# A change to a kernel

A Trainium2 kernel in raw Bass. Each change is traced through the code before it is run; then its result is given, and at the end why.

## The inputs

From the reference program:

~~~python
D_MODEL = 1024
BATCH = 1
SEQ = 256
DEPTH = 2
CHUNK = 64
HEAD_DIM = 64
ATT_HEADS = 8
ATT_KV_HEADS = 2
ATT_GROUP = ATT_HEADS // ATT_KV_HEADS
WINDOW = 128
WIN_CHUNKS = WINDOW // CHUNK
RET_HEADS = 4
RET_QK_DIM = 64
RET_V_DIM = 128
D_ATT = ATT_HEADS * HEAD_DIM
D_KV = ATT_KV_HEADS * HEAD_DIM
D_RQK = RET_HEADS * RET_QK_DIM
D_RET = RET_HEADS * RET_V_DIM
D_MIX = D_ATT + D_RET
D_IN = D_ATT + 2 * D_KV + 2 * D_RQK + 2 * D_RET
SPLIT_POINTS = [D_ATT, D_ATT + D_KV, D_ATT + 2 * D_KV, D_ATT + 2 * D_KV + D_RQK,
                D_ATT + 2 * D_KV + 2 * D_RQK, D_ATT + 2 * D_KV + 2 * D_RQK + D_RET]
N_BUCKETS = 32
MAX_DISTANCE = 128
D_FF = 2816
N_EXPERTS = 8
TOP_K = 2
N_DENSE = (DEPTH + 1) // 2
N_MOE = DEPTH // 2
EPS = 1e-6
NEG = -1e30
kernel_name = "hybrid_swa_sink_retention_moe_block"
f32 = jnp.float32
_drawn_inputs = setup_inputs
def setup_inputs(seed: int = 0) -> dict:
    key = jax.random.key(seed)
    ks = jax.random.split(key, 16)
    nrm = lambda k, shape, scale: jax.random.normal(k, shape, f32) * scale
    return {
        "x": nrm(ks[0], (BATCH, SEQ, D_MODEL), 1.0),
        "ln_mix": 1.0 + nrm(ks[1], (DEPTH, D_MODEL), 0.02),
        "w_in": nrm(ks[2], (DEPTH, D_MODEL, D_IN), D_MODEL ** -0.5),
        "w_out": nrm(ks[3], (DEPTH, D_MIX, D_MODEL), D_MIX ** -0.5),
        "rel_bias_table": nrm(ks[4], (N_BUCKETS, ATT_HEADS), 0.5),
        "sinks": nrm(ks[5], (DEPTH, ATT_HEADS), 1.0),
        "ln_ffn": 1.0 + nrm(ks[6], (DEPTH, D_MODEL), 0.02),
        "ffn_w_gate": nrm(ks[7], (N_DENSE, D_MODEL, D_FF), D_MODEL ** -0.5),
        "ffn_w_up": nrm(ks[8], (N_DENSE, D_MODEL, D_FF), D_MODEL ** -0.5),
        "ffn_w_down": nrm(ks[9], (N_DENSE, D_FF, D_MODEL), D_FF ** -0.5),
        "router_w": nrm(ks[10], (N_MOE, D_MODEL, N_EXPERTS), D_MODEL ** -0.5),
        "exp_w_gate": nrm(ks[11], (N_MOE, N_EXPERTS, D_MODEL, D_FF), D_MODEL ** -0.5),
        "exp_w_up": nrm(ks[12], (N_MOE, N_EXPERTS, D_MODEL, D_FF), D_MODEL ** -0.5),
        "exp_w_down": nrm(ks[13], (N_MOE, N_EXPERTS, D_FF, D_MODEL), D_FF ** -0.5),
        "ln_final": 1.0 + nrm(ks[14], (D_MODEL,), 0.02),
    }
def setup_inputs(seed=0):
    import zlib
    import numpy as np
    out = dict(_drawn_inputs(seed))
    spreads = {}
    factors = {'sinks': 3.158, 'ln_final': 2.878}
    for name, (base, spread) in spreads.items():
        noise = np.random.default_rng([zlib.crc32(name.encode()), seed]).standard_normal(out[name].shape)
        drawn = base * np.exp(spread * noise) if base else spread * noise
        out[name] = __import__('jax').numpy.asarray(drawn.astype(out[name].dtype))
    for name, factor in factors.items():
        out[name] = (out[name] * factor).astype(out[name].dtype)
    return out
~~~

## The kernel

This version passes the check below. Parts that the changes do not touch are left out, as marked.

~~~python
from contextlib import ExitStack
import numpy as np
import concourse.bass as bass
from concourse import mybir
F32 = mybir.dt.float32
F32R = mybir.dt.float32r
I32 = mybir.dt.int32
ALU = mybir.AluOpType
ACT = mybir.ActivationFunctionType
AX = mybir.AxisListType.X
P = 128
SEQ, D_MODEL, DEPTH = 256, 1024, 2
TT = SEQ // P
DK = D_MODEL // P
CHUNK, HEAD_DIM = 64, 64
NCH = SEQ // CHUNK
ATT_HEADS, KV_HEADS = 8, 2
PAIRS = ATT_HEADS // 2
RET_HEADS, RET_V = 4, 128
D_ATT = ATT_HEADS * HEAD_DIM
D_IN = 2304
COL_K, COL_V = 512, 640
COL_RQ, COL_RV, COL_RG = 768, 1280, 1792
N_BUCKETS, MAX_DISTANCE = 32, 128
D_FF = 2816
N_EXPERTS = 8
EPS = 1e-6
NEG = -1e30
REL = 192
UNIT = 2048
PIECE = UNIT // 2
RING = 11
HIGHS, LOWS = 6, 3
IN_N = 256
IN_UNITS = D_IN // IN_N
OUT_UNITS = DK // 2
FC = 256
NJ = D_FF // FC
FT = D_FF // P
GU_UNITS = 2 * NJ
DOWN_UNITS = FT // 2
FFN_UNITS = GU_UNITS + DOWN_UNITS
FFN_PIECES = 2 * FFN_UNITS
GU_PIECES = 2 * GU_UNITS
MIX_UNITS = IN_UNITS + OUT_UNITS
MIX_PIECES = 2 * MIX_UNITS
FRONT_UNITS = 2 * MIX_UNITS + FFN_UNITS
FRONT_PIECES = 2 * FRONT_UNITS
IN_PIECES = 2 * IN_UNITS
PROB_TURN, RET_TURN, ATT_OUT, RET_OUT, YR_TURN = 12, 13, 14, 17, 20
RET_SCORE = {15: (0, 1), 16: (2, 3)}
SPREAD_BANKS = (4, 5, 2, 3)
C_ID, C_IOTA, C_TRI, C_ONE, C_DEC = 0, 128, 256, 384, 512
C_COS = C_DEC + RET_HEADS * 256
C_SIN = C_COS + TT * 64
C_RANK = C_SIN + TT * 64
C_FOLD = C_RANK + TT * N_EXPERTS
C_ALL = C_FOLD + N_EXPERTS
CHOSEN = 1000.0
def by_pool(p):
    return p % 4 == 3
def lows(p, first=0):
    if p < first:
        done = [-sum(by_pool(q) == b for q in range(p + 1, first)) for b in (False, True)]
    else:
        done = [sum(by_pool(q) == b for q in range(first, p + 1)) for b in (False, True)]
    return done
def constants():
# ... lines 69 to 74 left out
    c[0:2 * N_EXPERTS, C_FOLD:C_FOLD + N_EXPERTS] = np.tile(np.eye(N_EXPERTS), (2, 1))
# ... lines 76 to 82 left out
    sign = np.tile([-1.0, 1.0], 32)
# ... lines 84 to 89 left out
def bucket_rows():
    rel = np.arange(REL) - 127
    half = N_BUCKETS // 2
    exact = half // 2
    dist = np.abs(rel)
    ratio = np.log(np.maximum(dist, 1).astype(np.float32) / np.float32(exact)).astype(np.float32)
    large = exact + (ratio / np.float32(np.log(MAX_DISTANCE / exact)) * np.float32(half - exact)).astype(np.int32)
    bucket = np.where(rel > 0, half, 0) + np.where(dist < exact, dist, np.minimum(large, half - 1))
    return (np.arange(N_BUCKETS)[:, None] == bucket[None, :]).astype(np.float32)
class Chain:
    def __init__(self, eng, sem):
        self.eng, self.sem, self.n = eng, sem, 0
    def __call__(self, ins):
        self.n += 1
        ins.then_inc(self.sem, 1)
        self.eng.wait_ge(self.sem, self.n)
    def also(self, ins):
        self.n += 1
        ins.then_inc(self.sem, 1)
def trunk(nc, x, ln_mix, w_in, w_out, rel_bias_table, sinks, ln_ffn, ffn_w_gate, ffn_w_up, ffn_w_down,
          router_w, exp_w_gate, exp_w_up, exp_w_down, ln_final, consts, buckets, out):
    with ExitStack() as ctx:
        def sb(name, shape, dt=F32):
            return ctx.enter_context(nc.sbuf_tensor(name, shape, dt))
        def sem(name):
            return ctx.enter_context(nc.semaphore(name))
# ... lines 116 to 118 left out
        x_sb = sb("x_sb", [P, TT, D_MODEL])
        aT_hi = sb("aT_hi", [P, DK, SEQ], F32R)
        aT_lo = sb("aT_lo", [P, DK, SEQ], F32R)
# ... lines 122 to 124 left out
        rstd = sb("rstd", [P, 3, 2])
# ... lines 126 to 147 left out
        def at(name, offset, shape, dt=F32):
            return nc.alloc_sbuf_tensor_at(name, shape, dt, offset=base_of + offset)
        y = at("y", 0, [P, TT, D_MODEL])
        xg_hi = at("xg_hi", 0, [P, TT, D_MODEL], F32R)
        xg = at("xg", 18432, [P, TT, D_MODEL])
# ... lines 153 to 175 left out
        gain = at("gain", 43008, [P, D_MODEL])
# ... lines 177 to 182 left out
        pick = at("pick", 32768, [P, TT, P], F32R)
# ... lines 184 to 186 left out
        psum = ctx.enter_context(nc.psum_tensor("psum", [P, 8, 512], F32))
        def bank(b):
            return psum[:, b, :]
        def turned(n, k):
            b = ((0, 1, 4, 5) if n == 2 else (0, 1, 2, 3))[k // 2]
            return psum[:, b, (k % 2) * SEQ:(k % 2 + 1) * SEQ]
        def gain_of(n, k):
            col = ((n % 2) * DEPTH + n // 2) * DK + k
            return gain_col[:, col:col + 1]
        def proj_bank(layer, u, t):
            return 4 + (2 * u + t + 2 * layer) % 4
        def xg_lo(t, k):
            return (aT_hi, aT_lo)[t][:, k, P:2 * P]
# ... lines 200 to 203 left out
        skew = nc.dram_tensor("skew", [ATT_HEADS, 64, REL], F32, kind="Internal").ap()
# ... lines 205 to 211 left out
        gain_landed, rw_landed = sem("gain_landed"), sem("rw_landed")
# ... lines 213 to 215 left out
        xg_made, xg_hi_made, xg_lo_made, router_done, lgT_out = (
            sem("xg_made"), sem("xg_hi_made"), sem("xg_lo_made"), sem("router_done"), sem("lgT_out"))
        squared, var_made, root_made = sem("squared"), sem("var_made"), sem("root_made")
        rstd_made = sem("rstd_made")
        h_turned, h_hi, h_lo = sem("h_turned"), sem("h_hi"), sem("h_lo")
# ... lines 221 to 230 left out
        x_added = sem("x_added")
# ... lines 232 to 237 left out
        picked, gathered, g_hi, g_lo = sem("picked"), sem("gathered"), sem("g_hi"), sem("g_lo")
        pick_turned, put_ready = sem("pick_turned"), sem("put_ready")
        put_cleared = sem("put_cleared")
        oe_hi_made, oe_lo_made, spread = sem("oe_hi_made"), sem("oe_lo_made"), sem("spread")
        banks_cleared, rstd_e_made = sem("banks_cleared"), sem("rstd_e_made")
        out_made, out_written = sem("out_made"), sem("out_written")
        vec_links, pool_links = sem("vec_links"), sem("pool_links")
        front = []
        for layer in range(DEPTH):
# ... lines 247 to 251 left out
        def landed_by(kind):
            return 32 if kind == "gu" else 16
# ... lines 254 to 264 left out
        def wait_lows(eng, p, lead=(0, 0), first=0):
            b = by_pool(p)
            eng.wait_ge((lo_vec, lo_pool)[b], lead[b] + lows(p, first)[b])
        assert FRONT_PIECES % 4 == FFN_PIECES % 4 and FFN_UNITS % RING == 0
        assert FFN_PIECES % HIGHS == 0 and FFN_PIECES % LOWS == 0
        def high_slot(p):
            return w_hi[:, (p - FRONT_PIECES) % HIGHS, :]
        def low_slot(p):
            return w_lo[:, (p - FRONT_PIECES) % LOWS, :]
        def raw_piece(slot, half):
            return raw[:, slot, half * PIECE:(half + 1) * PIECE]
        def high_part(act, p):
            if p >= FRONT_PIECES:
                return
            if p % 2 == 0:
                act.wait_ge(raw_landed[(p // 2) % RING], front_landed[p // 2])
            if p >= HIGHS:
                act.wait_ge(piece_used, p - HIGHS + 1)
            nc.scalar.activation(high_slot(p), raw_piece((p // 2) % RING, p % 2), ACT.Copy).then_inc(hi_made, 1)
        def low_part(eng, p, pool):
            if p >= FRONT_PIECES or by_pool(p) != pool:
                return
            eng.wait_ge(hi_made, p + 1)
            if p >= LOWS:
                eng.wait_ge(piece_used, p - LOWS + 1)
            eng.tensor_tensor(low_slot(p), raw_piece((p // 2) % RING, p % 2),
                              high_slot(p).bitcast(F32), ALU.subtract).then_inc((lo_vec, lo_pool)[pool], 1)
        def high_part_e(act, i, q):
            if q >= FFN_PIECES:
                return
            slot = e_slot[q // 2]
            if q % 2 == 0:
                act.wait_ge(raw_landed[slot], e_total[slot] * i + (front_total[slot] + e_landed[q // 2]))
            act.wait_ge(piece_used, FFN_PIECES * i + (FRONT_PIECES + q - HIGHS + 1))
            nc.scalar.activation(w_hi[:, q % HIGHS, :], raw_piece(slot, q % 2), ACT.Copy).then_inc(hi_made, 1)
        def low_part_e(eng, i, q, pool):
            if q >= FFN_PIECES or by_pool(q) != pool:
                return
            eng.wait_ge(hi_made, FFN_PIECES * i + (FRONT_PIECES + q + 1))
            eng.wait_ge(piece_used, FFN_PIECES * i + (FRONT_PIECES + q - LOWS + 1))
            eng.tensor_tensor(w_lo[:, q % LOWS, :], raw_piece(e_slot[q // 2], q % 2),
                              w_hi[:, q % HIGHS, :].bitcast(F32), ALU.subtract).then_inc((lo_vec, lo_pool)[pool], 1)
        block = ctx.enter_context(nc.Block())
        @block.sync
        def _(sp):
            def load(kind, slot, u, gate, up, down):
                if kind == "gu":
                    j, half = u // 2, u % 2
                    dst = raw[:, slot, :].rearrange("p (k g n) -> p k g n", k=4, g=2)
                    for g, w in enumerate((gate, up)):
                        src = w[half * 4 * P:(half + 1) * 4 * P, j * FC:(j + 1) * FC]
                        sp.dma_start(dst[:, :, g, :], src.rearrange("(k p) n -> p k n", p=P)).then_inc(raw_landed[slot], 16)
                else:
                    dst = raw[:, slot, :].rearrange("p (k n) -> p k n", k=2)
                    src = down[u * 2 * P:(u + 1) * 2 * P, :]
                    sp.dma_start(dst, src.rearrange("(k p) n -> p k n", p=P)).then_inc(raw_landed[slot], 16)
            def load_x(h):
                cols = slice(512 * h, 512 * (h + 1))
                sp.dma_start(x_sb[:, :, cols], x[0, :, cols].rearrange("(t p) d -> p t d", p=P)).then_inc(x_landed[h], 16)
# ... lines 324 to 350 left out
            def load_expert(i, e):
                for m in range(FFN_UNITS):
                    slot = e_slot[m]
                    freed = []
                    for half in range(2):
                        q = 2 * (m - RING) + half
                        b = by_pool(q % FFN_PIECES)
                        if q >= 0:
                            rel = lows(q)[b]
                        else:
                            rel = lows(FFN_PIECES + q, FFN_PIECES)[b]
                        freed.append(((lo_vec, lo_pool)[b], sp.to_reg(lows_e[b] * i + (lows_front[b] + rel))))
                    for s, value in freed:
                        sp.wait_ge(s, value)
                    if m < GU_UNITS:
                        j, hf = m // 2, m % 2
                        dst = raw[:, slot, :].rearrange("p (k g n) -> p k g n", k=4, g=2)
                        for g, w in enumerate((exp_w_gate, exp_w_up)):
                            src = w[0, bass.ds(e, 1), hf * 4 * P:(hf + 1) * 4 * P, j * FC:(j + 1) * FC]
                            sp.dma_start(dst[:, :, g, :], src.rearrange("e (k p) n -> p (e k) n", p=P)).then_inc(raw_landed[slot], 16)
                    else:
                        u = m - GU_UNITS
                        dst = raw[:, slot, :].rearrange("p (k n) -> p k n", k=2)
                        src = exp_w_down[0, bass.ds(e, 1), u * 2 * P:(u + 1) * 2 * P, :]
                        sp.dma_start(dst, src.rearrange("e (k p) n -> p (e k) n", p=P)).then_inc(raw_landed[slot], 16)
            with sp.Fori(0, N_EXPERTS) as i:
                load_expert(i, i)
            sp.wait_ge(route_ready, 1)
            n = sp.value_load(passes_i[0:1, 0:1], min_val=1, max_val=2)
            with sp.If(n > 1):
                with sp.Fori(N_EXPERTS, 2 * N_EXPERTS) as i:
                    load_expert(i, i - N_EXPERTS)
            with sp.Else():
                pass
            for t in range(TT):
                sp.wait_ge(out_made, t + 1)
                sp.dma_start(out[0, t * P:(t + 1) * P, :], y[:, t, :]).then_inc(out_written, 16)
            sp.wait_ge(out_written, 16 * TT)
        @block.gpsimd
        def _(pool):
            pool.dma_start(sink_all[:], sinks.rearrange("l h -> (l h)").partition_broadcast(P)).then_inc(sinks_landed, 16)
# ... lines 392 to 435 left out
            pool.wait_ge(gain_landed, 16)
            pool.wait_ge(x_added, 12)
            for t in range(TT):
                pool.tensor_tensor(xg[:, t, :], x_sb[:, t, :], gain[:], ALU.mult).then_inc(xg_made, 1)
            pool.wait_ge(router_done, 1)
            for t in range(TT):
                pool.wait_ge(xg_hi_made, t + 1)
                pool.tensor_tensor((aT_hi, aT_lo)[t][:, :, P:2 * P], xg[:, t, :].rearrange("p (k d) -> p k d", d=P),
                                   xg_hi[:, t, :].bitcast(F32).rearrange("p (k d) -> p k d", d=P), ALU.subtract).then_inc(xg_lo_made, 1)
            pool.wait_ge(xg_made, TT)
            pool.dma_start(gain[:], ln_final.partition_broadcast(P)).then_inc(gain_landed, 16)
            pool.wait_ge(route_ready, 1)
            n = pool.value_load(passes_i[0:1, 0:1], min_val=1, max_val=2)
            with pool.Fori(0, n * N_EXPERTS) as i:
                for q in range(FFN_PIECES):
                    low_part_e(pool, i, q, True)
        @block.scalar
        def _(act):
            high = lambda p: high_part(act, p)
            act.dma_start(cst[:, 0:P], consts[:, 0:P]).then_inc(i_landed, 16)
            act.dma_start(gain_rows[2 * DK:4 * DK, :], ln_ffn.rearrange("l (k d) -> (l k) d", d=P)).then_inc(g_landed, 16)
            act.dma_start(bucket_sb[:], buckets).then_inc(t_landed, 16)
            def norm_squares(n):
                if n == 0:
                    for h in range(2):
                        act.wait_ge(x_landed[h], 16)
                elif n < 4:
                    act.wait_ge(x_added, 4 * n)
                for t in range(TT):
                    nc.scalar.activation(squares[:, t, :], x_sb[:, t, :], ACT.Square,
                                         accum_out=ssum[:, t:t + 1]).then_inc(squared, 1)
            def norm_root(n):
                act.wait_ge(var_made, n + 1)
                nc.scalar.activation(rstd[:, 1, :], rstd[:, 0, :], ACT.Sqrt).then_inc(root_made, 1)
            def turned_high(n, tiles=range(DK)):
                for k in tiles:
                    if k % 2 == 0:
                        act.wait_ge(h_turned, 4 * n + k // 2 + 1)
                    nc.scalar.activation(aT_hi[:, k, :], turned(n, k), ACT.Copy, scale=gain_of(n, k)).then_inc(h_hi, 1)
# ... lines 475 to 563 left out
                def dense_high(j):
                    act.wait_ge(hid_turned, j + 1)
                    nc.scalar.activation(hdT_hi[:, 2 * j:2 * j + 2, :], bank(4 + j % 2).rearrange("p (k t) -> p k t", k=2),
                                         ACT.Copy).then_inc(hidT_hi, 1)
# ... lines 568 to 584 left out
            for t in range(TT):
                act.wait_ge(xg_made, t + 1)
                nc.scalar.activation(xg_hi[:, t, :], xg[:, t, :], ACT.Copy).then_inc(xg_hi_made, 1)
            act.wait_ge(gap_made, 1)
            nc.scalar.activation(rc[4][:], rc[3][:], ACT.Exp).then_inc(e2_made, 1)
            act.wait_ge(route_ready, 1)
            n_pass = act.value_load(passes_i[0:1, 0:1], min_val=1, max_val=2)
            def gather_high(i):
                act.wait_ge(gathered, i + 1)
                for b in range(2):
                    ins = nc.scalar.activation(aT_hi[:, 4 * b:4 * b + 4, 0:P], bank(2 + b).rearrange("p (k t) -> p k t", k=4), ACT.Copy)
                    ins.then_inc(g_hi, 1)
            def output_high(i):
                act.wait_ge(piece_used, FFN_PIECES * i + FRONT_PIECES)
                for b in range(2):
                    nc.scalar.activation(oe_hi[:, 512 * b:512 * (b + 1)], bank(6 + b), ACT.Copy).then_inc(oe_hi_made, 1)
            with act.Fori(0, n_pass * N_EXPERTS) as i:
                nc.scalar.activation(table_first[:], ssum[:, 0:1], ACT.Silu)
                for q in range(HIGHS):
                    if q == 2:
                        gather_high(i)
                    if q == HIGHS - 1:
                        act.wait_ge(banks_cleared, 1)
                        output_high(i)
                    high_part_e(act, i, q)
                for q in range(FFN_PIECES):
                    j = q // 4
                    if q < GU_PIECES and q % 4 == 3:
# ... lines 613 to 615 left out
                        if j >= 2:
                            act.wait_ge(e_turned, NJ * i + (j - 1))
                        nc.scalar.activation(hid_e[:, j % 2, :], psum[:, j % 2, 0:FC], ACT.Silu, scale=rstd_e[:]).then_inc(e_gate, 1)
                    if q % 4 == 1 and 1 <= j <= NJ:
                        act.wait_ge(e_turned, NJ * i + j)
                        nc.scalar.activation(heT_hi[:, 2 * (j - 1):2 * j, :], psum[:, 4 + (j - 1) % 2, 0:256].rearrange("p (k t) -> p k t", k=2),
                                             ACT.Copy).then_inc(e_hi, 1)
                    if q == 9:
                        act.wait_ge(pick_turned, i + 1)
                        nc.scalar.activation(put[:], psum[:, 2, 0:TT * P], ACT.Copy).then_inc(put_ready, 1)
                    high_part_e(act, i, q + HIGHS)
            output_high(n_pass * N_EXPERTS)
            nc.scalar.activation(table_first[:], rstd[:, 0, 0:1], ACT.Sqrt)
            for t in range(TT):
                act.wait_ge(x_added, n_pass * (4 * N_EXPERTS) + (16 + 2 * (t - 1)))
                nc.scalar.activation(squares[:, t, :], x_sb[:, t, :], ACT.Square, accum_out=ssum[:, t:t + 1]).then_inc(squared, 1)
            for t in range(TT):
                act.wait_ge(var_made, 5 + t)
                nc.scalar.activation(rstd[:, 1, t:t + 1], rstd[:, 0, t:t + 1], ACT.Sqrt).then_inc(root_made, 1)
        @block.vector
        def _(dve):
            link = Chain(dve, vec_links)
            low = lambda p: low_part(dve, p, False)
            def factor(var, root, scratch, fac):
                link(dve.reciprocal(fac, root))
                link(dve.tensor_tensor(scratch, fac, fac, ALU.mult))
                link(dve.tensor_tensor(scratch, scratch, var, ALU.mult))
                link(dve.tensor_scalar(scratch, scratch, -0.5, 1.5, ALU.mult, ALU.add))
                return dve.tensor_tensor(fac, fac, scratch, ALU.mult)
            def norm_var(n):
                dve.wait_ge(squared, TT * (n + 1))
                dve.tensor_scalar(rstd[:, 0, :], ssum[:], 1.0 / D_MODEL, EPS, ALU.mult, ALU.add).then_inc(var_made, 1)
            def norm_factor(n):
                dve.wait_ge(root_made, n + 1)
                factor(rstd[:, 0, :], rstd[:, 1, :], newton[:, 0, 0:2], rstd[:, 2, :]).then_inc(rstd_made, 1)
                dve.wait_ge(rstd_made, n + 1)
            def turned_low(n, tiles=range(DK)):
                for k in tiles:
                    dve.wait_ge(h_hi, DK * n + (k | 1) + 1)
                    dve.scalar_tensor_tensor(out=aT_lo[:, k, :], in0=turned(n, k), scalar=gain_of(n, k), in1=aT_hi[:, k, :].bitcast(F32),
                                             op0=ALU.mult, op1=ALU.subtract).then_inc(h_lo, 1)
            def add_to_x(n, banks, last):
                for half in range(2):
                    for t in range(TT):
                        if 2 * half + t < 3:
                            dve.wait_ge(product_out, 3 * n + 2 * half + t + 1)
                        else:
                            dve.wait_ge(piece_used, last + 1)
                        xs = x_sb[:, t, 512 * half:512 * (half + 1)]
                        dve.tensor_tensor(xs, bank(banks[2 * t + half]), xs, ALU.add).then_inc(x_added, 1)
# ... lines 666 to 810 left out
            top1, col, top2, gap, e2, total, part1, part2, diff = (buf[:] for buf in rc)
            def wide(c):
                return c.unsqueeze(2).to_broadcast([P, TT, N_EXPERTS])
            def first_largest(values, top, hot):
                link(dve.tensor_reduce(top, values, AX, ALU.max))
                link(dve.tensor_tensor(tmp, values, wide(top), ALU.is_equal))
                link(dve.tensor_tensor(tmp, tmp, order, ALU.mult))
                link(dve.tensor_reduce(col, tmp, AX, ALU.max))
                link(dve.tensor_tensor(hot, tmp, wide(col), ALU.is_equal))
            first_largest(lg, top1, hot1)
# ... lines 821 to 824 left out
            norm_factor(3)
            dve.tensor_tensor(gap, diff, rstd[:, 2, :], ALU.mult).then_inc(gap_made, 1)
            dve.wait_ge(mask_made, 1)
            dve.wait_ge(ranked, 1)
# ... lines 829 to 831 left out
            def mark_slots(i):
                for t in range(TT):
                    slot = posx[:, t, i:i + 1] if isinstance(i, int) else posx[:, t, bass.ds(i, 1)]
                    dve.tensor_scalar(pick[:, t, :], iota, slot, None, ALU.is_equal).then_inc(picked, 1)
            def gather_low(i):
                for b in range(2):
                    dve.wait_ge(g_hi, 2 * i + (b + 1))
                    dve.tensor_tensor(aT_lo[:, 4 * b:4 * b + 4, 0:P], bank(2 + b).rearrange("p (k t) -> p k t", k=4),
                                      aT_hi[:, 4 * b:4 * b + 4, 0:P].bitcast(F32), ALU.subtract).then_inc(g_lo, 1)
            def rstd_low(i):
                dve.wait_ge(gathered, i + 1)
                dve.tensor_copy(rstd_e[:], psum[:, 5, 300:301]).then_inc(rstd_e_made, 1)
            def output_low(i):
                for b in range(2):
                    dve.wait_ge(oe_hi_made, 2 * i + (b + 1))
                    cols = slice(512 * b, 512 * (b + 1))
                    dve.tensor_tensor(oe_lo[:, cols], bank(6 + b), oe_hi[:, cols].bitcast(F32), ALU.subtract).then_inc(oe_lo_made, 1)
            def add_output(i):
                dve.wait_ge(x_added, 4 * i + 12)
                for t in range(TT):
                    for half in range(2):
                        dve.wait_ge(spread, 4 * i + (2 * t + half + 1))
                        xs = x_sb[:, t, 512 * half:512 * (half + 1)]
                        dve.scalar_tensor_tensor(out=xs, in0=bank(SPREAD_BANKS[2 * t + half]), scalar=gatex[:, t, bass.ds(i, 1)], in1=xs,
                                                 op0=ALU.mult, op1=ALU.add).then_inc(x_added, 1)
            mark_slots(0)
            link.also(dve.tensor_scalar(posx[:, :, 8:16], posx[:, :, 0:8], -float(P), None, ALU.add))
# ... lines 859 to 871 left out
            dve.wait_ge(route_ready, 1)
            n_pass = dve.value_load(passes_i[0:1, 0:1], min_val=1, max_val=2)
            with dve.Fori(0, n_pass * N_EXPERTS) as i:
                rstd_low(i)
                gather_low(i)
                for q in range(LOWS):
                    low_part_e(dve, i, q, False)
                output_low(i)
                for q in range(FFN_PIECES):
# ... lines 881 to 887 left out
                    if q % 4 == 1 and 1 <= j <= NJ:
                        dve.wait_ge(e_hi, NJ * i + j)
                        cols = slice(2 * (j - 1), 2 * j)
                        dve.tensor_tensor(heT_lo[:, cols, :], psum[:, 4 + (j - 1) % 2, 0:256].rearrange("p (k t) -> p k t", k=2),
                                          heT_hi[:, cols, :].bitcast(F32), ALU.subtract).then_inc(e_lo, 1)
                    if q == 48:
                        dve.wait_ge(pick_turned, i + 1)
# ... lines 895 to 898 left out
            add_output(turns)
            dve.wait_ge(x_added, n_pass * (4 * N_EXPERTS) + 16)
            dve.wait_ge(gain_landed, 32)
            for t in range(TT):
                one = slice(t, t + 1)
                dve.wait_ge(squared, 4 * TT + t + 1)
                dve.tensor_scalar(rstd[:, 0, one], ssum[:, one], 1.0 / D_MODEL, EPS, ALU.mult, ALU.add).then_inc(var_made, 1)
                dve.wait_ge(root_made, 5 + t)
                factor(rstd[:, 0, one], rstd[:, 1, one], newton[:, 0, one], rstd[:, 2, one]).then_inc(rstd_made, 1)
                dve.wait_ge(rstd_made, 5 + t)
                dve.scalar_tensor_tensor(out=y[:, t, :], in0=x_sb[:, t, :], scalar=rstd[:, 2, one], in1=gain[:],
                                         op0=ALU.mult, op1=ALU.mult).then_inc(out_made, 1)
        @block.tensor
        def _(pe):
            def turn(dst, src):
                return pe.matmul(dst, src, ident, is_transpose=True, start=True, stop=True, skip_group_check=True)
            def mm(dst, a, b, start, stop):
                return pe.matmul(dst, a, b, start=start, stop=stop, skip_group_check=True)
            def turn_h(n):
                for half in range(2):
                    if n == 0:
                        pe.wait_ge(x_landed[half], 16)
                    for t in range(TT):
                        if n > 0:
                            pe.wait_ge(x_added, 4 * (n - 1) + 2 * half + t + 1)
                        for k in range(4 * half, 4 * half + 4):
                            ins = turn(turned(n, k)[:, t * P:(t + 1) * P], x_sb[:, t, k * P:(k + 1) * P])
                            if t == 1 and k % 2 == 1:
                                ins.then_inc(h_turned, 1)
                    if n == 0 and half == 0:
                        pe.wait_ge(g_landed, 32)
                        pe.matmul(psum[:, 7, 2 * REL:2 * REL + 4 * DK], gain_rows[:], ident[0:4 * DK, 0:4 * DK], is_transpose=True,
                                  start=True, stop=True, skip_group_check=True).then_inc(gain_turned, 1)
            def piece(p, products, i=None, each=False):
                r = p if i is not None else p - FRONT_PIECES
                high, low = w_hi[:, r % HIGHS, :], w_lo[:, r % LOWS, :]
                if i is None:
                    pe.wait_ge(hi_made, p + 1)
                else:
                    pe.wait_ge(hi_made, FFN_PIECES * i + (FRONT_PIECES + p + 1))
                for dst, hi, lo, cols, start, stop in products:
                    mm(dst, hi, high[:, cols], start, False)
                    mm(dst, lo, high[:, cols], False, False)
                if i is None:
                    wait_lows(pe, p)
                else:
                    b = by_pool(p)
                    pe.wait_ge((lo_vec, lo_pool)[b], lows_e[b] * i + (lows_front[b] + lows(p)[b]))
                for n, (dst, hi, lo, cols, start, stop) in enumerate(products):
                    ins = mm(dst, hi, low[:, cols], False, stop)
                    if each and n < len(products) - 1:
                        ins.then_inc(product_out, 1)
                ins.then_inc(piece_used, 1)
            pe.wait_ge(i_landed, 16)
            first = 0
            for layer in range(DEPTH):
# ... lines 955 to 962 left out
                for s in range(MIX_PIECES):
                    if s < IN_PIECES:
                        u, half = s // 2, s % 2
                        if s < 2:
                            pe.wait_ge(h_hi, 2 * DK * layer + 4 * (s + 1))
                            pe.wait_ge(h_lo, 2 * DK * layer + 4 * (s + 1))
                        if s == 2 and layer == 0:
                            pe.wait_ge(rows_out, 2)
                        if half == 0 and u >= 2:
                            pe.wait_ge(proj_act, IN_UNITS * layer + u - 1)
                            pe.wait_ge(proj_vec, IN_UNITS * layer + u - 1)
                        prods = []
                        for t in range(TT):
                            for k in range(4):
                                kk = 4 * half + k
                                toks = slice(t * P, (t + 1) * P)
                                prods.append((psum[:, proj_bank(layer, u, t), 0:IN_N], aT_hi[:, kk, toks], aT_lo[:, kk, toks],
                                              slice(k * IN_N, (k + 1) * IN_N), kk == 0, kk == DK - 1))
                        piece(first + s, prods)
                    else:
                        k = s - IN_PIECES
                        if k == 0:
# ... lines 985 to 1079 left out
                for s in range(FFN_PIECES):
                    j = s // 4
                    if s < GU_PIECES:
                        if s in (0, 2, 3):
                            pe.wait_ge(h_hi, DK + max(4, 2 * (s + 1)))
                            pe.wait_ge(h_lo, DK + max(4, 2 * (s + 1)))
                        if s % 4 == 0 and j >= 2:
                            pe.wait_ge(hid_made, 2 * (j - 1))
                        prods = []
                        for t in range(TT):
                            for k in range(2):
                                kk = 2 * (s % 4) + k
                                toks = slice(t * P, (t + 1) * P)
                                prods.append((bank((2 * j + t) % 4), aT_hi[:, kk, toks], aT_lo[:, kk, toks],
                                              slice(512 * k, 512 * (k + 1)), kk == 0, kk == DK - 1))
                        piece(first + s, prods)
                    else:
                        ft = s - GU_PIECES
                        if ft == 0:
# ... lines 1099 to 1136 left out
            mm(psum[:, 5, 8:24], ones, mask3[:, 0:16], False, False)
            mm(psum[:, 5, 16:24], ones, mask3[:, 0:8], False, True).then_inc(ranked, 1)
            def gather(count):
                pe.wait_ge(picked, count)
                for t in range(TT):
                    mm(psum[:, 5, 300:301], pick[:, t, :].bitcast(F32), rstd[:, 2, t:t + 1], t == 0, t == TT - 1)
                for part in range(2):
                    for k in range(DK):
                        dst = psum[:, 2 + k // 4, (k % 4) * P:(k % 4 + 1) * P]
                        for t in range(TT):
                            tokens = xg_lo(t, k) if part else xg_hi[:, t, k * P:(k + 1) * P]
                            first_one, last_one = part == t == k % 4 == 0, part == t == 1 and k % 4 == 3
                            ins = mm(dst, tokens, pick[:, t, :], first_one, last_one)
                    if part == 0:
                        pe.wait_ge(xg_lo_made, TT)
                ins.then_inc(gathered, 1)
            def spread_out(i):
                pe.wait_ge(oe_hi_made, 2 * i + 2)
                pe.wait_ge(oe_lo_made, 2 * i + 2)
                for t in range(TT):
                    for half in range(2):
                        cols = slice(512 * half, 512 * (half + 1))
                        b = SPREAD_BANKS[2 * t + half]
                        mm(bank(b), put[:, t * P:(t + 1) * P], oe_hi[:, cols], True, False)
                        mm(bank(b), put[:, t * P:(t + 1) * P], oe_lo[:, cols], False, True).then_inc(spread, 1)
            pe.wait_ge(rstd_made, 4)
            pe.wait_ge(xg_hi_made, TT)
            gather(2)
            pe.wait_ge(put_cleared, 3)
            for b in range(2):
                ins = mm(bank(6 + b), put[:, 0:P], oe_hi[:, 512 * b:512 * (b + 1)], True, True)
            ins.then_inc(banks_cleared, 1)
            pe.wait_ge(route_ready, 1)
            n_pass = pe.value_load(passes_i[0:1, 0:1], min_val=1, max_val=2)
            with pe.Fori(0, n_pass * N_EXPERTS) as i:
                pe.wait_ge(g_hi, 2 * i + 2)
                pe.wait_ge(g_lo, 2 * i + 2)
                for q in range(FFN_PIECES):
                    j = q // 4
                    if q < GU_PIECES:
                        if q % 4 == 0 and j >= 2:
                            pe.wait_ge(e_hid, NJ * i + (j - 1))
                        prods = []
# ... lines 1180 to 1212 left out
                        pe.wait_ge(e_hi, NJ * i + (NJ - 1))
                        pe.wait_ge(e_lo, NJ * i + (NJ - 1))
                        gather(2 * i + 4)
            spread_out(n_pass * N_EXPERTS)
_INS = ["x", "ln_mix", "w_in", "w_out", "rel_bias_table", "sinks", "ln_ffn", "ffn_w_gate", "ffn_w_up", "ffn_w_down",
        "router_w", "exp_w_gate", "exp_w_up", "exp_w_down", "ln_final"]
def kernel(**inputs):
    import concourse.bacc as bacc
    from concourse.bass_utils import run_bass_kernel_spmd
    nc = bacc.Bacc("TRN2", target_bir_lowering=False, num_devices=1)
    arrays = {f"in_{name}": np.ascontiguousarray(inputs[name]) for name in _INS}
    arrays["const_tables"] = constants()
    arrays["const_buckets"] = bucket_rows()
    args = [nc.dram_tensor(name, a.shape, mybir.dt.from_np(a.dtype), kind="ExternalInput").ap() for name, a in arrays.items()]
    out = nc.dram_tensor("out", (1, SEQ, D_MODEL), F32, kind="ExternalOutput").ap()
    trunk(nc, *args, out)
    r = run_bass_kernel_spmd(nc, [arrays], core_ids=[0])
    return r.results[0]["out"]
~~~

## The check

Each version is built for the chip and then run in the instruction-level simulator with its race detector on. The run must end, and the outputs must be finite and agree with the reference within bounds. A version can fail by a data race, a semaphore race, a deadlock, NaN or inf, wrong values, a read of memory that it has not written, or a refusal by the build. The simulator fills memory that was never written with NaN and refuses most reads of bytes that still belong to an earlier tile.

## Change 1, to the kernel above

~~~diff
--- before.py
+++ after.py
@@ -239,8 +239,8 @@
         pick_turned, put_ready = sem("pick_turned"), sem("put_ready")
         put_cleared = sem("put_cleared")
         oe_hi_made, oe_lo_made, spread = sem("oe_hi_made"), sem("oe_lo_made"), sem("spread")
-        banks_cleared, rstd_e_made = sem("banks_cleared"), sem("rstd_e_made")
-        out_made, out_written = sem("out_made"), sem("out_written")
+        banks_cleared, rstd_gathered, rstd_e_made = sem("banks_cleared"), sem("rstd_gathered"), sem("rstd_e_made")
+        out_made0, out_made1, out_written = sem("out_made0"), sem("out_made1"), sem("out_written")
         vec_links, pool_links = sem("vec_links"), sem("pool_links")
         front = []
         for layer in range(DEPTH):
@@ -382,10 +382,13 @@
                     load_expert(i, i - N_EXPERTS)
             with sp.Else():
                 pass
-            for t in range(TT):
-                sp.wait_ge(out_made, t + 1)
-                sp.dma_start(out[0, t * P:(t + 1) * P, :], y[:, t, :]).then_inc(out_written, 16)
-            sp.wait_ge(out_written, 16 * TT)
+            sp.wait_ge(out_made0, 1)
+            sp.dma_start(out[0, 0:P, :], y[:, 0, :]).then_inc(out_written, 16)
+            for half in range(2):
+                cols = slice(512 * half, 512 * (half + 1))
+                sp.wait_ge(out_made1, half + 1)
+                sp.dma_start(out[0, P:2 * P, cols], y[:, 1, cols]).then_inc(out_written, 16)
+            sp.wait_ge(out_written, 48)
         @block.gpsimd
         def _(pool):
             pool.dma_start(sink_all[:], sinks.rearrange("l h -> (l h)").partition_broadcast(P)).then_inc(sinks_landed, 16)
@@ -449,6 +452,9 @@
             with pool.Fori(0, n * N_EXPERTS) as i:
                 for q in range(FFN_PIECES):
                     low_part_e(pool, i, q, True)
+            pool.wait_ge(gain_landed, 32)
+            pool.wait_ge(x_added, n * (4 * N_EXPERTS) + 14)
+            pool.tensor_tensor(xg[:, 0, :], x_sb[:, 0, :], gain[:], ALU.mult).then_inc(xg_made, 1)
         @block.scalar
         def _(act):
             high = lambda p: high_part(act, p)
@@ -590,10 +596,10 @@
             act.wait_ge(route_ready, 1)
             n_pass = act.value_load(passes_i[0:1, 0:1], min_val=1, max_val=2)
             def gather_high(i):
-                act.wait_ge(gathered, i + 1)
                 for b in range(2):
-                    ins = nc.scalar.activation(aT_hi[:, 4 * b:4 * b + 4, 0:P], bank(2 + b).rearrange("p (k t) -> p k t", k=4), ACT.Copy)
-                    ins.then_inc(g_hi, 1)
+                    act.wait_ge(gathered, 2 * i + (b + 1))
+                    nc.scalar.activation(aT_hi[:, 4 * b:4 * b + 4, 0:P], bank(2 + b).rearrange("p (k t) -> p k t", k=4),
+                                         ACT.Copy).then_inc(g_hi, 1)
             def output_high(i):
                 act.wait_ge(piece_used, FFN_PIECES * i + FRONT_PIECES)
                 for b in range(2):
@@ -629,9 +635,11 @@
             for t in range(TT):
                 act.wait_ge(x_added, n_pass * (4 * N_EXPERTS) + (16 + 2 * (t - 1)))
                 nc.scalar.activation(squares[:, t, :], x_sb[:, t, :], ACT.Square, accum_out=ssum[:, t:t + 1]).then_inc(squared, 1)
-            for t in range(TT):
                 act.wait_ge(var_made, 5 + t)
                 nc.scalar.activation(rstd[:, 1, t:t + 1], rstd[:, 0, t:t + 1], ACT.Sqrt).then_inc(root_made, 1)
+            act.wait_ge(xg_made, TT + 1)
+            act.wait_ge(rstd_made, 5)
+            nc.scalar.activation(y[:, 0, :], xg[:, 0, :], ACT.Copy, scale=rstd[:, 2, 0:1]).then_inc(out_made0, 1)
         @block.vector
         def _(dve):
             link = Chain(dve, vec_links)
@@ -813,8 +821,10 @@
                 return c.unsqueeze(2).to_broadcast([P, TT, N_EXPERTS])
             def first_largest(values, top, hot):
                 link(dve.tensor_reduce(top, values, AX, ALU.max))
-                link(dve.tensor_tensor(tmp, values, wide(top), ALU.is_equal))
-                link(dve.tensor_tensor(tmp, tmp, order, ALU.mult))
+                for t in range(TT):
+                    step = link if t == TT - 1 else link.also
+                    step(dve.scalar_tensor_tensor(out=tmp[:, t, :], in0=values[:, t, :], scalar=top[:, t:t + 1], in1=order[:, t, :],
+                                                  op0=ALU.is_equal, op1=ALU.mult))
                 link(dve.tensor_reduce(col, tmp, AX, ALU.max))
                 link(dve.tensor_tensor(hot, tmp, wide(col), ALU.is_equal))
             first_largest(lg, top1, hot1)
@@ -833,13 +843,12 @@
                 for t in range(TT):
                     slot = posx[:, t, i:i + 1] if isinstance(i, int) else posx[:, t, bass.ds(i, 1)]
                     dve.tensor_scalar(pick[:, t, :], iota, slot, None, ALU.is_equal).then_inc(picked, 1)
-            def gather_low(i):
-                for b in range(2):
-                    dve.wait_ge(g_hi, 2 * i + (b + 1))
-                    dve.tensor_tensor(aT_lo[:, 4 * b:4 * b + 4, 0:P], bank(2 + b).rearrange("p (k t) -> p k t", k=4),
-                                      aT_hi[:, 4 * b:4 * b + 4, 0:P].bitcast(F32), ALU.subtract).then_inc(g_lo, 1)
+            def gather_low(i, b):
+                dve.wait_ge(g_hi, 2 * i + (b + 1))
+                dve.tensor_tensor(aT_lo[:, 4 * b:4 * b + 4, 0:P], bank(2 + b).rearrange("p (k t) -> p k t", k=4),
+                                  aT_hi[:, 4 * b:4 * b + 4, 0:P].bitcast(F32), ALU.subtract).then_inc(g_lo, 1)
             def rstd_low(i):
-                dve.wait_ge(gathered, i + 1)
+                dve.wait_ge(rstd_gathered, i + 1)
                 dve.tensor_copy(rstd_e[:], psum[:, 5, 300:301]).then_inc(rstd_e_made, 1)
             def output_low(i):
                 for b in range(2):
@@ -872,9 +881,11 @@
             dve.wait_ge(route_ready, 1)
             n_pass = dve.value_load(passes_i[0:1, 0:1], min_val=1, max_val=2)
             with dve.Fori(0, n_pass * N_EXPERTS) as i:
+                gather_low(i, 0)
+                low_part_e(dve, i, 0, False)
+                gather_low(i, 1)
                 rstd_low(i)
-                gather_low(i)
-                for q in range(LOWS):
+                for q in range(1, LOWS):
                     low_part_e(dve, i, q, False)
                 output_low(i)
                 for q in range(FFN_PIECES):
@@ -906,8 +917,10 @@
                 dve.wait_ge(root_made, 5 + t)
                 factor(rstd[:, 0, one], rstd[:, 1, one], newton[:, 0, one], rstd[:, 2, one]).then_inc(rstd_made, 1)
                 dve.wait_ge(rstd_made, 5 + t)
-                dve.scalar_tensor_tensor(out=y[:, t, :], in0=x_sb[:, t, :], scalar=rstd[:, 2, one], in1=gain[:],
-                                         op0=ALU.mult, op1=ALU.mult).then_inc(out_made, 1)
+            for half in range(2):
+                cols = slice(512 * half, 512 * (half + 1))
+                dve.scalar_tensor_tensor(out=y[:, 1, cols], in0=x_sb[:, 1, cols], scalar=rstd[:, 2, 1:2], in1=gain[:, cols],
+                                         op0=ALU.mult, op1=ALU.mult).then_inc(out_made1, 1)
         @block.tensor
         def _(pe):
             def turn(dst, src):
@@ -929,14 +942,17 @@
                         pe.wait_ge(g_landed, 32)
                         pe.matmul(psum[:, 7, 2 * REL:2 * REL + 4 * DK], gain_rows[:], ident[0:4 * DK, 0:4 * DK], is_transpose=True,
                                   start=True, stop=True, skip_group_check=True).then_inc(gain_turned, 1)
-            def piece(p, products, i=None, each=False):
+            def piece(p, products, i=None, each=False, tiles=None):
                 r = p if i is not None else p - FRONT_PIECES
                 high, low = w_hi[:, r % HIGHS, :], w_lo[:, r % LOWS, :]
                 if i is None:
                     pe.wait_ge(hi_made, p + 1)
                 else:
                     pe.wait_ge(hi_made, FFN_PIECES * i + (FRONT_PIECES + p + 1))
-                for dst, hi, lo, cols, start, stop in products:
+                for n, (dst, hi, lo, cols, start, stop) in enumerate(products):
+                    if tiles:
+                        pe.wait_ge(h_hi, tiles[n])
+                        pe.wait_ge(h_lo, tiles[n])
                     mm(dst, hi, high[:, cols], start, False)
                     mm(dst, lo, high[:, cols], False, False)
                 if i is None:
@@ -963,22 +979,20 @@
                 for s in range(MIX_PIECES):
                     if s < IN_PIECES:
                         u, half = s // 2, s % 2
-                        if s < 2:
-                            pe.wait_ge(h_hi, 2 * DK * layer + 4 * (s + 1))
-                            pe.wait_ge(h_lo, 2 * DK * layer + 4 * (s + 1))
                         if s == 2 and layer == 0:
                             pe.wait_ge(rows_out, 2)
                         if half == 0 and u >= 2:
                             pe.wait_ge(proj_act, IN_UNITS * layer + u - 1)
                             pe.wait_ge(proj_vec, IN_UNITS * layer + u - 1)
-                        prods = []
-                        for t in range(TT):
-                            for k in range(4):
+                        prods, tiles = [], []
+                        for k in range(4):
+                            for t in range(TT):
                                 kk = 4 * half + k
                                 toks = slice(t * P, (t + 1) * P)
+                                tiles.append(2 * DK * layer + kk + 1)
                                 prods.append((psum[:, proj_bank(layer, u, t), 0:IN_N], aT_hi[:, kk, toks], aT_lo[:, kk, toks],
                                               slice(k * IN_N, (k + 1) * IN_N), kk == 0, kk == DK - 1))
-                        piece(first + s, prods)
+                        piece(first + s, prods, tiles=tiles if u == 0 else None)
                     else:
                         k = s - IN_PIECES
                         if k == 0:
@@ -1080,19 +1094,19 @@
                 for s in range(FFN_PIECES):
                     j = s // 4
                     if s < GU_PIECES:
-                        if s in (0, 2, 3):
-                            pe.wait_ge(h_hi, DK + max(4, 2 * (s + 1)))
-                            pe.wait_ge(h_lo, DK + max(4, 2 * (s + 1)))
                         if s % 4 == 0 and j >= 2:
                             pe.wait_ge(hid_made, 2 * (j - 1))
-                        prods = []
+                        prods, tiles = [], []
                         for t in range(TT):
                             for k in range(2):
                                 kk = 2 * (s % 4) + k
                                 toks = slice(t * P, (t + 1) * P)
+                                tiles.append(DK + max(kk + 1, 2 * t + 2))
                                 prods.append((bank((2 * j + t) % 4), aT_hi[:, kk, toks], aT_lo[:, kk, toks],
                                               slice(512 * k, 512 * (k + 1)), kk == 0, kk == DK - 1))
-                        piece(first + s, prods)
+                        if s == 4:
+                            pe.wait_ge(h_lo, 2 * DK)
+                        piece(first + s, prods, tiles=tiles if j == 0 else None)
                     else:
                         ft = s - GU_PIECES
                         if ft == 0:
@@ -1138,8 +1152,6 @@
             mm(psum[:, 5, 16:24], ones, mask3[:, 0:8], False, True).then_inc(ranked, 1)
             def gather(count):
                 pe.wait_ge(picked, count)
-                for t in range(TT):
-                    mm(psum[:, 5, 300:301], pick[:, t, :].bitcast(F32), rstd[:, 2, t:t + 1], t == 0, t == TT - 1)
                 for part in range(2):
                     for k in range(DK):
                         dst = psum[:, 2 + k // 4, (k % 4) * P:(k % 4 + 1) * P]
@@ -1147,10 +1159,16 @@
                             tokens = xg_lo(t, k) if part else xg_hi[:, t, k * P:(k + 1) * P]
                             first_one, last_one = part == t == k % 4 == 0, part == t == 1 and k % 4 == 3
                             ins = mm(dst, tokens, pick[:, t, :], first_one, last_one)
+                            if last_one:
+                                ins.then_inc(gathered, 1)
                     if part == 0:
                         pe.wait_ge(xg_lo_made, TT)
-                ins.then_inc(gathered, 1)
-            def spread_out(i):
+                for t in range(TT):
+                    ins = mm(psum[:, 5, 300:301], pick[:, t, :].bitcast(F32), rstd[:, 2, t:t + 1], t == 0, t == TT - 1)
+                ins.then_inc(rstd_gathered, 1)
+            def spread_out(i, final=False):
+                if not final:
+                    pe.wait_ge(rstd_e_made, i + 1)
                 pe.wait_ge(oe_hi_made, 2 * i + 2)
                 pe.wait_ge(oe_lo_made, 2 * i + 2)
                 for t in range(TT):
@@ -1169,10 +1187,11 @@
             pe.wait_ge(route_ready, 1)
             n_pass = pe.value_load(passes_i[0:1, 0:1], min_val=1, max_val=2)
             with pe.Fori(0, n_pass * N_EXPERTS) as i:
-                pe.wait_ge(g_hi, 2 * i + 2)
-                pe.wait_ge(g_lo, 2 * i + 2)
                 for q in range(FFN_PIECES):
                     j = q // 4
+                    if q in (0, 2):
+                        pe.wait_ge(g_hi, 2 * i + (q // 2 + 1))
+                        pe.wait_ge(g_lo, 2 * i + (q // 2 + 1))
                     if q < GU_PIECES:
                         if q % 4 == 0 and j >= 2:
                             pe.wait_ge(e_hid, NJ * i + (j - 1))
@@ -1213,7 +1232,7 @@
                         pe.wait_ge(e_hi, NJ * i + (NJ - 1))
                         pe.wait_ge(e_lo, NJ * i + (NJ - 1))
                         gather(2 * i + 4)
-            spread_out(n_pass * N_EXPERTS)
+            spread_out(n_pass * N_EXPERTS, final=True)
 _INS = ["x", "ln_mix", "w_in", "w_out", "rel_bias_table", "sinks", "ln_ffn", "ffn_w_gate", "ffn_w_up", "ffn_w_down",
         "router_w", "exp_w_gate", "exp_w_up", "exp_w_down", "ln_final"]
 def kernel(**inputs):
~~~

### Trace

1. Hunks in order.
 - Semaphores: adds `rstd_gathered`; `out_made` becomes `out_made0`/`out_made1`.
 - SP tail: three output DMAs, `out_written` 48.
 - Pool tail: new `xg[:, 0, :]` write, `xg_made` to 3.
 - `gather_high`: waits per bank (2, 3) on `gathered`.
 - ACT tail: Sqrt moves inside the t loop; ACT writes `y[:, 0, :]`.
 - `first_largest`: two ops fused per t on `tmp`.
 - `gather_low(i, b)`, `rstd_low` on `rstd_gathered`, DVE loop head reordered.
 - DVE tail: writes only `y[:, 1, cols]`.
 - `piece(..., tiles)`; mix and dense waits on `h_hi`/`h_lo` become per product.
 - `gather`: rstd matmul (bank 5, col 300) moves last; `gathered` counts 2 per gather.
 - `spread_out`: new `rstd_e_made` wait; PE loop waits split at q = 0 and 2.

2. Output counts. `out_made0` comes once from ACT. `out_made1` comes twice from DVE, in order, so values 1 and 2 name halves 0 and 1. Three DMAs of 16 make 48, and the only `out_written` wait is for the full 48, so partial DMA counts cannot satisfy it. The destinations are disjoint. Closed by `sp.wait_ge(out_written, 48)`.

3. Pool's tail. `x_added` is 12 before the experts. `add_output` runs for i = 0..8n-1 and once more at the end, adding 4 each, for a total of 32n+16. With t outer, 32n+14 means both halves of `x_sb[:, 0, :]` are final: n=1 gives 46 of 48. Only DVE increments there. `gain` is reloaded by the second DMA, and `gain_landed` 32 needs both DMAs complete. The first was awaited before the second was issued, so 32 is unambiguous. `xg_made` goes 2 to 3 on Pool alone.
 All operands are SBUF fp32, legal for GpSimd.

4. Does Pool's `xg` write (offset 18432, 4096 bytes for t=0) hit live bytes? Its old readers were ACT's `xg_hi` copy and Pool's own subtraction, whose completion PE awaits through `xg_lo_made` before gathering; `x_added` follows from that. `squares` is written on ACT at `x_added` 12 in norm 3, just when Pool writes `xg`, so the passing schedule already needs those apart. `y` and `xg_hi` end at 8192; `gain` starts at 43008.
 Placement of `oe_hi`, `oe_lo`, `put` is left out. An overlap with these would matter, since PE may still be in the t=1 spread at 32n+14. No printed line shows one; it stays unverified.

5. ACT's `y[:, 0, :]` shares bytes with `xg_hi[:, 0, :]`. The last reader is the last in-loop gather, before the final spread on PE. The Trainium skill's TensorE page states that matmuls start and complete in program order, so `spread` reaching its final counts covers the gather. DVE's last adds wait on that, and ACT waits on `x_added` and `rstd_made` 5. The same chain covers DVE's `y[:, 1]`. ACT's scale `rstd[:, 2, 0:1]` is finished at 5; the later factor writes column 1 only.

6. Tail deadlock? ACT t=0: squared 9, waits `var_made` 5. DVE, after its adds, waits squared 9, gives var 5, waits `root_made` 5; ACT supplies it, then goes on to t=1: squared 10, var 6, root 6. DVE's `rstd_made` 5 and 6 need no more. Then ACT waits `xg_made` 3, which needs nothing from the ACT tail. No cycle. DVE reads column 1 only after `rstd_made` 6.

7. `first_largest`. `wide(top)` shows `top` is [P, TT], so `top[:, t:t+1]` is a legal [P, 1] scalar. The result is (values == top) * order, as before. `link.also` raises n without a wait; the t=1 `link` waits for the new n, which requires both increments. The two writes touch different t slices. The following reduce therefore sees both.

8. Gather counts. `last_one` is true only at part=1, t=1, k=3 or 7, hence two increments. Gather 0 gives 1, 2; iteration 5's data gives 11, 12, matching `2 * i + (b + 1)`. Bank 2 is complete at k=3, so ACT reads bank 2 while PE writes bank 3: different banks. ACT then writes `aT_hi[:, 0:4, 0:P]` while PE reads `xg_lo` at k=4..7, columns P:2P: disjoint. DVE's `aT_lo` write is likewise disjoint. Earlier gate/up readers of columns 0:P precede the gather on PE.

9. Could bank 5 be overwritten before `rstd_low` now that `g_lo` no longer implies it? In-loop users of bank 5 are the odd hidden transposes and `spread_out`. The transposed hidden tiles depend on DVE's `e_hid`, made after `rstd_low` in DVE order. `spread_out(i)` waits `rstd_e_made` i+1 explicitly, and `oe_lo_made` also follows `rstd_low`. At the gather, `e_hi`/`e_lo` NJ*i+10 cover tile 9, the last in bank 5 (tile 10 is bank 4). Bank 5 is safe.
 For `rstd_e` itself, DVE's earlier `e_hid` work already followed the previous Silus. Its made-wait on ACT is in left-out lines; the increment is unchanged.

10. Does the late rstd matmul read a changed `pick`? DVE re-marks after `pick_turned`, which PE issues after the gather and completes later. At the end, `rstd[:, 2]` is rewritten only after the final spread. Closed by PE completion order.

11. DVE reorder, first trip: ACT does highs 0 and 1, then both gather copies; DVE does low bank 2, weight low 0, low bank 3, rstd, weight lows 1 and 2, then `output_low`. ACT's `output_high` at q=5 follows its gather and waits on the previous expert's pieces. PE q=0 needs bank-2 tiles and low 0; q=1 needs low 1, whose predecessors need nothing from PE q=0. q=2 waits 2i+2. If expert pieces use kk = 2(q%4)+k as the dense ones do (lines left out), q=0,1 read tiles 0..3 and q=2,3 tiles 4..7. Middle trip i=4: waits 9, then 10. No cycle.

12. Mix tiles. n=2*layer, so the threshold 16*layer+kk+1 matches. s=0 reaches 4 and s=1 reaches 8; u=1 needs no more. Layer 0 writes banks 4, 5 while the turned tiles sit in 0..3. Layer 1 has turned tiles in 0, 1, 4, 5 and u=0 writes 6, 7; u=1 takes 4, 5 after all 8 were read by both engines. Swapping t and k keeps kk=0 first and kk=7 last in each bank, so each bank still has one group.

13. Dense tiles (n=1, base 8). Bank 0 holds tiles 0, 1; bank 1 holds 2, 3. s=0 t=0 waits 10, so bank 0 is drained; t=1 waits 12, so bank 1 is drained. Without the `2 * t + 2` term this would collide. s=1: 11, 12, then 12, 12. s=3 waits 16, so j=1 in banks 2, 3 is clear; the s=4 wait repeats that. `h_lo` is included each time, covering DVE's read too.

14. Weighing: no printed access is left unordered and every count matches. The riskiest is Pool's early write to `xg`, ordered by `x_added` 32n+14, with hidden placements the remaining doubt. The next is bank reuse in the dense start, closed by `tiles.append(DK + max(kk + 1, 2 * t + 2))`. The forecast is a pass.

Verdict before the run: it passes the check (chance of passing: 83 in 100).

### Result

The version passed the check.

## Why change 1 passed

A near version failed with a data race:

~~~text
PsumBankConflict: PSUM bank conflict (core 0): PE WRITE(psum) and the earlier DVE READ(psum) both use PSUM bank 0, partitions 0-31, and nothing orders them: the earlier instruction is DVE instruction #104 and engine PE is only synchronized with DVE instructions through #102.
[cut]
~~~

From that version to this one:

~~~diff
--- before.py
+++ after.py
@@ -953,7 +953,6 @@
                     if tiles:
                         pe.wait_ge(h_hi, tiles[n])
+                        pe.wait_ge(h_lo, tiles[n])
                     mm(dst, hi, high[:, cols], start, False)
-                    if tiles:
-                        pe.wait_ge(h_lo, tiles[n])
                     mm(dst, lo, high[:, cols], False, False)
                 if i is None:
~~~

The easiest place to break is the dense start, where the piece-wide waits became per-product ones. For `n` = 1, `turned` keeps tiles 0 and 1 in bank 0 and tiles 2 and 3 in bank 1. At `j` = 0 the products write `bank((2 * j + t) % 4)`, that is bank 0 and then bank 1. Each tile has two readers: ACT's `turned_high`, counted by `h_hi`, and DVE's `turned_low`, counted by `h_lo`.

DVE waits for `h_hi` at `DK * n + (k | 1) + 1`, which is 10 for tiles 0 and 1. PE's first product waits for the same 10, so `h_hi` alone lets PE write bank 0 just as DVE may start reading it. The line that prevents this is `pe.wait_ge(h_lo, tiles[n])`, placed before `mm(dst, hi, high[:, cols], start, False)`.

The near version waited for `h_lo` only before the second matmul, which is enough for the operand `aT_lo` but not for the bank. Its message names a PE write and an earlier DVE read of bank 0, with PE synchronized through DVE #102 and not #104. Likely these are the first dense matmul and a `turned_low`: the mix pieces at `u` = 0 write banks 4 to 7. The rule, one engine at a time per bank and quadrant, is in the message and the Trainium skill's PSUM page.

On a chip. No chip run of this version is shown, and a pass in the simulator leaves that open.

The trace in hindsight. The forecast was right. Step 13 decided it: thresholds 10 and 12 drain banks 0 and 1, and it adds that "`h_lo` is included each time, covering DVE's read too". The near run supports exactly that wait. Step 14 quotes only the `max(kk + 1, 2 * t + 2)` threshold, which sets the count but not which readers are covered.

Step 4 is false in "PE awaits through `xg_lo_made` before gathering": the wait stands under `if part == 0:` after the `part` 0 matmuls, so it precedes only `part` 1. Its conclusion stands.

Step 4's buffer overlaps, step 9's `e_hid` order, step 10's marking after `pick_turned` and step 11's expert indices rested on left-out lines. The pass settles these for the simulated run only.

To carry over. When a PE wait is split per product and moved toward its operand, check that before the first matmul into a PSUM bank it still covers every engine reading that bank's old contents, not only the engine that makes the operand.
